# A change to a kernel

A Trainium2 kernel in raw Bass. Each change is traced through the code before it is run; then its result is given, and at the end why.

## The inputs

From the reference program:

~~~python
D_MODEL = 1024
BATCH = 1
SEQ = 256
DEPTH = 4
N_MIXERS = 3
N_A = (DEPTH + 2) // 3
N_B = (DEPTH + 1) // 3
N_C = DEPTH // 3
BLOCK = 128
N_META = 16
PAD = BLOCK - N_META
NEG = -1e30
DEEPNORM_ALPHA = (2.0 * DEPTH) ** 0.25
DEEPNORM_BETA = (8.0 * DEPTH) ** -0.25
LN_EPS = 1e-5
RMS_EPS = 1e-6
FOX_HEADS = 16
FOX_HEAD_DIM = 64
FOX_GATE_BIAS = 4.0
SWA_Q_HEADS = 16
SWA_KV_HEADS = 2
SWA_HEAD_DIM = 64
WINDOW = 128
ROPE_THETA = 500000.0
ROPE_DIM = SWA_HEAD_DIM // 4
MLA_HEADS = 16
MLA_Q_LORA = 384
MLA_KV_LORA = 256
MLA_NOPE = 64
MLA_ROPE = 32
MLA_V = 64
MLA_ROPE_THETA = 10000.0
D_FF = 2816
CONV_W = 3
kernel_name = "hybrid_fox_swa_mla_convffn_trunk"
~~~

The reference program's inputs, by name, type and shape:

~~~text
x: float32 [1, 256, 1024]
meta_tokens: float32 [16, 1024]
ln1_g: float32 [4, 1024]
ln1_b: float32 [4, 1024]
ln2_g: float32 [4, 1024]
ln2_b: float32 [4, 1024]
fox_w_in: float32 [2, 1024, 3088]
fox_b_f: float32 [2, 16]
fox_w_o: float32 [2, 1024, 1024]
swa_w_in: float32 [1, 1024, 1280]
swa_sinks: float32 [1, 16]
swa_w_o: float32 [1, 1024, 1024]
mla_w_a: float32 [1, 1024, 672]
mla_g_q: float32 [1, 384]
mla_g_kv: float32 [1, 256]
mla_w_uq: float32 [1, 384, 1536]
mla_w_ukv: float32 [1, 256, 2048]
mla_w_o: float32 [1, 1024, 1024]
ffn_w_in: float32 [4, 1024, 5632]
ffn_conv_w: float32 [4, 3, 5632]
ffn_conv_b: float32 [4, 5632]
ffn_w_out: float32 [4, 2816, 1024]
~~~

## The kernel

This version passes the check below. Parts that the changes do not touch are left out, as marked.

~~~python
from contextlib import ExitStack
import numpy as np
import concourse.bass as bass
from concourse import mybir
F32 = mybir.dt.float32
F32R = mybir.dt.float32r
ALU = mybir.AluOpType
ACT = mybir.ActivationFunctionType
P = 128
D = 1024
DC = D // P
SEQ = 256
N_META = 16
T = SEQ + N_META
DEPTH = 4
# ... lines 16 to 19 left out
HEADS = 16
HD = 64
ROPE_DIM = HD // 4
WINDOW = 128
Q_LORA, KV_LORA, MLA_ROPE = 384, 256, 32
D_FF = 2816
FC = D_FF // P
FA = 14
LAT = 8
UNIT = 8 * P
# ... lines 30 to 41 stand in the diff
class Stage:
    def __init__(self, name, panels, units, body=None):
        self.name, self.panels, self.units = name, panels, units
        self.body = body or len(panels)
        self.turns = len(panels) // self.body
        self.body_units = units // self.turns
    def new_units(self, j):
        before = {u for p in self.panels[:j] for u, _, _ in p}
        return sorted({u for u, _, _ in self.panels[j]} - before)
def whole(name, n, body=None):
    return Stage(name, [[(j, k, k) for k in range(DC)] for j in range(n)], n, body)
# ... lines 53 to 56 left out
def down(name):
    one = [(u, t, sum(DOWN_TILES[:u]) + t) for u in range(3) for t in range(DOWN_TILES[u])]
    return Stage(name, [[(3 * j + u, t, k) for u, t, k in one] for j in range(DC)], 3 * DC, 4)
MIXER = {
    "fox": [whole("v", 8, 4), whole("q", 8, 4), whole("k", 8, 4), whole("o", 8, 4)],
    "swa": [whole("v", 1), whole("k", 1), whole("q", 8, 4), whole("o", 8, 4)],
    "mla": [whole("a", 6), parts("v", 8, 2, 4), parts("q", 8, 3, 2), parts("r", 4, 3, 2),
# ... lines 64 to 66 left out
def plan():
    u = p = 0
    layers = []
    for kind in KINDS:
# ... lines 71 to 77 left out
LAYERS, N_UNITS, N_PANELS = plan()
ROPES = [sum({"fox": 0, "swa": 1 + 8, "mla": 1 + 4}[k] for k in KINDS[:a + 1]) for a in range(DEPTH)]
def const_columns():
    at, n = {}, 0
    for name, width in (
        ("ident", P), ("ones", P), ("perm_swa", P), ("perm_mla", P),
        ("mask_causal", SW), ("mask_window", SW),
        ("cos_swa", T), ("sin_swa", T), ("cos_mla", T), ("sin_mla", T),
        ("ln", DEPTH * 2 * 2 * DC), ("conv", DEPTH * 2 * FC * 4), ("sinks", HEADS),
        ("gate_b", 2), ("gate_w", 2 * DC * 16), ("rms_g", 5),
    ):
        at[name] = (n, n + width)
        n += width
    return at, n
CONST, N_CONST = const_columns()
def build_program(nc, x, weights, consts, out):
    with ExitStack() as ctx:
        def sb(name, shape, dt=F32):
            return ctx.enter_context(nc.sbuf_tensor(name, shape, dt))
        def sem(name):
            return ctx.enter_context(nc.semaphore(name))
        h = sb("h", [P, DC, T])
        h_hi = sb("h_hi", [P, DC, T], F32R)
        h_lo = sb("h_lo", [P, DC, T], F32R)
        hid_hi = sb("hid_hi", [P, FA, T], F32R)
        hid_lo = sb("hid_lo", [P, FA, T], F32R)
        with nc.sbuf_tensor("hid2", [P, 2, FC - FA, T], F32R) as hid2:
            pass
        keys = sb("keys", [P, HEADS, T])
        q_all = sb("q_all", [P, DC, T])
        q_rope = sb("q_rope", [P, 4, T])
        v_tok = sb("v_tok", [P, 3, D])
        raw = [sb(f"raw{s}", [P, UNIT]) for s in range(RING)]
        w_hi = [sb(f"w_hi{s}", [P, UNIT], F32R) for s in range(RING)]
# ... lines 112 to 120 stand in the diff
        rinv = sb("rinv", [P, 2, 3])
        y = sb("y", [P, 4, T])
        gated = sb("gated", [P, T])
        squares = sb("squares", [P, 2, T])
# ... lines 125 to 130 stand in the diff
            return cst[0:rows, a:b]
        ident, ones = c("ident"), c("ones")
        ln_par = c("ln").rearrange("p (n two k) -> p n two k", two=2, k=DC)
        conv_par = c("conv").rearrange("p (l j w) -> p l j w", l=DEPTH, w=4)
        gate_w = c("gate_w").rearrange("p (n k m) -> p n k m", n=2, k=DC)
        x_view = x.rearrange("k p t -> p k t")
# ... lines 137 to 139 left out
        panel_done, bank_free = sem("panel_done"), sem("bank_free")
        init_done = sem("init_done")
# ... lines 142 to 145 left out
        staged, scored, masked, negated = sem("staged"), sem("scored"), sem("masked"), sem("negated")
        exped, normed, transposed = sem("exped"), sem("normed"), sem("transposed")
        pt_copied, v_staged, mixed = sem("pt_copied"), sem("v_staged"), sem("mixed")
        o_hi, o_split = sem("o_hi"), sem("o_split")
        v_turned, v_copied = sem("v_turned"), sem("v_copied")
        ones_row, decay_moved = sem("ones_row"), sem("decay_moved")
        gate_done, gate_act, decay_done = sem("gate_done"), sem("gate_act"), sem("decay_done")
        swapped, roped = sem("swapped"), sem("roped")
# ... lines 154 to 158 left out
        class Own:
# ... lines 160 to 162 left out
            def turn(self, i, per, first=0):
                if not self.looping:
                    self.base += self.k
                self.i, self.per, self.k, self.looping = i, per, 0, True
                self.off = self.base - first * per
            def turned(self, turns):
                assert self.k == self.per, (self.k, self.per)
                self.base += turns * self.per
                self.k, self.looping = 0, False
            def link(self, ins):
                ins.then_inc(self.s, 1)
                self.k += 1
                value = self.i * self.per + (self.off + self.k) if self.looping else self.base + self.k
                self.eng.wait_ge(self.s, value)
        def bank(p):
            return ps[:, p % BANKS, 0:T]
        def at(buf, i):
            return buf[:, i, :] if isinstance(i, int) else \
                buf[:, bass.ds(i, 1), :].rearrange("p o t -> p (o t)")
        def turns(eng, n, emit, first=0):
# ... lines 183 to 189 left out
        def _(sp):
            sp.dma_start(h[:], x_view).then_inc(x_landed, 16)
            sp.dma_start(raw[0][:], weights[0]).then_inc(raw_landed[0], 16)
            sp.dma_start(cst[:], consts).then_inc(const_landed, 16)
            for u in range(1, RING):
                sp.dma_start(raw[u][:], weights[u]).then_inc(raw_landed[u], 16)
            def unit(u, s):
                sp.wait_ge(lo_ready, u - (RING - 1))
                src = weights[u] if isinstance(u, int) else weights[bass.ds(u, 1)].rearrange("a p n -> p (a n)")
                sp.dma_start(raw[s][:], src).then_inc(raw_landed[s], 16)
# ... lines 200 to 205 left out
            for chunk in range(DC):
                sp.wait_ge(affine_done, 8 * (2 * DEPTH - 1) + chunk + 1)
                sp.dma_start(out[chunk], h[:, chunk, N_META:T]).then_inc(out_stored, 16)
            sp.wait_ge(out_stored, 16 * DC)
        @block.tensor
        def _(pe):
            def panel(s, u0, p0, i, j, rhs, ready=None):
                pn = i * s.body + (p0 + j)
                b = bank(p0 + j)
                if not (isinstance(pn, int) and pn < BANKS):
                    pe.wait_ge(bank_free, pn - (BANKS - 1))
                tiles = s.panels[j]
                new = set(s.new_units(j))
                for n, (u, t, k) in enumerate(tiles):
                    un = i * s.body_units + (u0 + u)
                    first = u in new
# ... lines 222 to 235 left out
            def gemm(layer, name, rhs, ready=None, after=None, straight=False):
                s, u0, p0 = LAYERS[layer][name]
                def turn(i):
                    for j in range(s.body):
                        panel(s, u0, p0, i, j, rhs, ready)
                        if after is not None:
                            after(i, j)
                if straight:
                    for i in range(s.turns):
                        turn(i)
                else:
                    turns(pe, s.turns, turn)
# ... lines 248 to 251 left out
            def from_latent(first):
                return lambda k: (hid_hi[:, LAT + first + k, :], hid_lo[:, LAT + first + k, :])
# ... lines 254 to 259 left out
            n_v = [0]
            def turn_values(layer, n, stage):
                s, _, p0 = LAYERS[layer][stage]
                pe.wait_ge(bank_free, p0 + len(s.panels))
                for m in range(n):
                    b = ps[:, 4 + m % 2]
# ... lines 266 to 278 stand in the diff
                    if scoring:
# ... lines 280 to 322 stand in the diff
                for k in range(DC):
                    pe.wait_ge(squared, 8 * n + k + 1)
                    pe.matmul(ps[:, 6, 0:T], ones, squares[:, k % 2, :], start=k == 0,
                              stop=k == DC - 1).then_inc(square_used, 1)
            n_swap = [0]
            n_fox = 0
            pe.wait_ge(const_landed, 16)
            for a, kind in enumerate(KINDS):
                nr = norm_ready(2 * a)
                if kind == "fox":
                    gemm(a, "v", from_h, nr, straight=a == 0)
                    turn_values(a, 8, "v")
                    pe.wait_ge(v_copied, n_v[0])
                    gemm(a, "q", from_h)
                    for k in range(DC):
                        m = pe.matmul(ps[0:16, 6, 0:T], gate_w[:, n_fox, k, :], h[:, k, :],
                                      start=k == 0, stop=k == DC - 1)
# ... lines 340 to 344 left out
                elif kind == "swa":
# ... lines 346 to 348 left out
                    def swap(src, done):
                        pe.wait_ge(bank_free, done)
                        pe.wait_ge(roped, n_swap[0])
                        pe.matmul(ps[:, 7, 0:T], perm, src, start=True, stop=True).then_inc(swapped, 1)
# ... lines 353 to 357 left out
                    def after(i, j):
                        pe.wait_ge(bank_free, i * 4 + (pq + j + 1))
                        pe.wait_ge(roped, i * 4 + (base + j))
# ... lines 361 to 364 left out
                else:
                    perm = c("perm_mla")
                    gemm(a, "a", from_h, nr)
                    pe.wait_ge(bank_free, LAYERS[a]["a"][2] + 6)
                    pe.wait_ge(roped, n_swap[0])
                    pe.matmul(ps[:, 7, 0:T], perm, q_all[:, 5, :], start=True, stop=True).then_inc(swapped, 1)
# ... lines 371 to 378 left out
                    pe.wait_ge(v_copied, n_v[0])
                    gemm(a, "q", from_latent(0))
                    pr = LAYERS[a]["r"][2]
                    base = n_swap[0]
                    def after(i, j):
                        pe.wait_ge(bank_free, pr + j + 1)
                        pe.wait_ge(roped, base + j)
                        pe.matmul(ps[:, 7, 0:T], perm, q_rope[:, j, :], start=True, stop=True).then_inc(swapped, 1)
# ... lines 387 to 389 left out
                pe.wait_ge(v_copied, n_v[0])
                pe.wait_ge(bank_free, LAYERS[a]["o"][2])
                if ROPES[a]:
                    pe.wait_ge(roped, ROPES[a])
# ... lines 394 to 402 left out
        def _(act):
            own = Own(act, act_own)
            def split_hi(u):
# ... lines 406 to 409 left out
                act.activation(w_hi[slot][:], raw[slot][:], ACT.Copy).then_inc(hi_ready, 1)
            def units_of(layer, name, i, j):
                s, u0, _ = LAYERS[layer][name]
                for u in s.new_units(j):
                    first = u0 + u + AHEAD
                    if isinstance(i, int) and i * s.body_units + first >= N_UNITS:
                        continue
                    yield (i * s.body_units + first, first % RING,
                           i * (s.body_units // RING) + (first // RING + 1)
                           if s.turns > 1 else first // RING + 1)
            def gemm(layer, name, evac=None, links=0, straight=False):
                s, _, p0 = LAYERS[layer][name]
                def turn(i):
                    own.turn(i, links)
                    for j in range(s.body):
                        for u in units_of(layer, name, i, j):
                            split_hi(u)
                        if evac is not None:
                            evac(i, j, i * s.body + (p0 + j))
                if straight:
                    for i in range(s.turns):
                        turn(i)
                else:
                    turns(act, s.turns, turn)
                own.turned(s.turns)
            n_v = [0]
            def copy_values(n):
                for m in range(n):
                    act.wait_ge(v_turned, n_v[0] + m + 1)
                    b = ps[:, 4 + m % 2]
                    act.activation(v_tok[0:16, 2, m * P:(m + 1) * P], b[0:16, 2 * P:3 * P], ACT.Copy)
                    act.activation(v_tok[:, 0:2, m * P:(m + 1) * P],
# ... lines 442 to 482 stand in the diff
                    if outputs and j % 2 == 1:
                        act.wait_ge(mixed, hn + (h0 - 3))
# ... lines 485 to 496 stand in the diff
                    if n or k >= 2:
                        act.wait_ge(square_used, 8 * n + k - 1)
                    act.activation(squares[:, k % 2, :], h[:, k, :], ACT.Square).then_inc(squared, 1)
                act.wait_ge(square_used, 8 * n + 8)
                act.activation(rstd[:], ps[:, 6, 0:T], ACT.Sqrt, bias=eps[:, 0:1]).then_inc(std_done, 1)
                last = n == 2 * DEPTH - 1
                for k in range(DC if not last else 0):
                    act.wait_ge(rescaled, 8 * n + k + 1)
                    act.activation(h_hi[:, k, :], h[:, k, :], ACT.Identity, scale=ln_par[:, n, 0, k:k + 1],
                                   bias=ln_par[:, n, 1, k:k + 1]).then_inc(norm_hi, 1)
            act.wait_ge(x_landed, 16)
            for k in range(DC):
                act.activation(h_hi[:, k, :], h[:, k, :], ACT.Copy).then_inc(norm_hi, 1)
# ... lines 510 to 516 stand in the diff
                    gemm(a, "v", straight=a == 0)
                    copy_values(8)
                    gemm(a, "q")
                    z, mag, e, u1, lnu = (y[0:16, 0, :], y[0:16, 1, :], y[0:16, 2, :], y[0:16, 3, :], gated[0:16, :])
                    act.wait_ge(gate_done, n_fox + 1)
                    gb = CONST["gate_b"][0] + n_fox
                    bias = cst[0:16, gb:gb + 1]
                    act.activation(z, ps[0:16, 6, 0:T], ACT.Identity, bias=bias)
                    own.link(act.activation(mag, ps[0:16, 6, 0:T], ACT.Abs, bias=bias))
                    own.link(act.activation(e, mag, ACT.Exp, scale=-1.0))
                    own.link(act.activation(u1, e, ACT.Identity, bias=1.0))
# ... lines 528 to 530 left out
                elif kind == "swa":
# ... lines 532 to 535 left out
                else:
                    gemm(a, "a")
                    pa = LAYERS[a]["a"][2]
                    act.wait_ge(bank_free, pa + 5)
                    for k in range(5):
                        if k >= 4:
                            act.wait_ge(lat_sum, k - 3)
                        act.activation(y[:, k % 4, :], q_all[:, k, :], ACT.Square).then_inc(lat_sq, 1)
                    for k, (width, at_sum) in enumerate(((Q_LORA, 3), (KV_LORA, 5))):
                        act.wait_ge(lat_sum, at_sum)
                        act.activation(squares[:, k, :], ps[:, 5 + k, 0:T], ACT.Sqrt, scale=float(D) / width,
                                       bias=eps[:, 1:2]).then_inc(lat_std, 1)
                    g0 = CONST["rms_g"][0]
                    for k in range(5):
                        act.wait_ge(lat_scaled, k + 1)
                        act.activation(hid_hi[:, LAT + k, :], q_all[:, k, :], ACT.Identity,
                                       scale=cst[:, g0 + k:g0 + k + 1]).then_inc(lat_hi, 1)
                    gemm(a, "v")
                    copy_values(8)
# ... lines 555 to 563 stand in the diff
                def up(i, j, pn):
                    pr, which = j // 2, j % 2
                    s = 2 * pr + which
                    idx = i * 4 + j
                    par = conv_par[:, a]
                    col = (lambda w: par[:, idx, w:w + 1]) if isinstance(idx, int) else \
                        (lambda w: par[:, bass.ds(idx, 1), w])
                    act.wait_ge(panel_done, pn + 1)
                    act.activation(y[:, s, :], bank(LAYERS[a]["up"][2] + j), ACT.Identity,
                                   scale=col(2), bias=col(3)).then_inc(conv_begun, 1)
                    if which:
                        cn = i * 2 + (FC * a + pr)
                        act.wait_ge(bank_free, pn)
                        act.activation(y[:, s - 1, :], y[:, s - 1, :], ACT.Silu).then_inc(silu_done, 1)
                        act.wait_ge(gate_mul, cn + 1)
                        dst = up_dst[0](i, pr)
                        act.activation(dst, gated[:], ACT.Copy).then_inc(hid_hi_done, 1)
                up_dst = [None]
                s, _, p0 = LAYERS[a]["up"]
                def up_turn(i):
                    for j in range(4):
                        for u in units_of(a, "up", i, j):
                            split_hi(u)
                        up(i, j, i * 4 + (p0 + j))
                up_dst[0] = lambda i, pr: at(hid_hi, i * 2 + pr)
                turns(act, FA // 2, up_turn)
                up_dst[0] = lambda i, pr: at(hid2[:, 0], i * 2 + (pr - FA))
                turns(act, FC // 2, up_turn, first=FA // 2)
                gemm(a, "down", straight=a == DEPTH - 1)
                norm(2 * a + 1)
        @block.gpsimd
        def _(pool):
# ... lines 596 to 602 stand in the diff
                if n:
                    pool.wait_ge(mu_done, n)
                own.link(pool.memset(total[:], 0.0))
                for k in range(DC):
                    pool.wait_ge(bank_free, p0 + k + 1)
                    pool.tensor_tensor(total[:], total[:], h[:, k, :], ALU.add).then_inc(resid_added, 1)
                    pool.wait_ge(resid_added, 8 * n + k + 1)
                last = n == 2 * DEPTH - 1
                for k in range(DC):
                    if last:
                        pool.wait_ge(rescaled, 8 * n + k + 1)
                    else:
# ... lines 615 to 622 stand in the diff
                    pool.wait_ge(decay_done, n_fox + 1)
# ... lines 624 to 629 stand in the diff
        def _(dve):
            own = Own(dve, dve_own)
            copy = dve.tensor_copy
            def tt(out_, a_, b_, op):
                return dve.tensor_tensor(out_, a_, b_, op)
            def split_lo(u, slot):
                dve.wait_ge(hi_ready, u + 1)
                tt(w_lo[slot][:], raw[slot][:], w_hi[slot][:].bitcast(F32), ALU.subtract).then_inc(lo_ready, 1)
            def split_units(layer, name, i, j):
                s, u0, _ = LAYERS[layer][name]
                for u in s.new_units(j):
                    first = u0 + u + AHEAD
                    if isinstance(i, int) and i * s.body_units + first >= N_UNITS:
                        continue
                    split_lo(i * s.body_units + first, first % RING)
            def gemm(layer, name, evac, links=0, straight=False):
                s, _, p0 = LAYERS[layer][name]
                def turn(i):
                    own.turn(i, links)
                    for j in range(s.body):
                        split_units(layer, name, i, j)
                        dve.wait_ge(panel_done, i * s.body + (p0 + j + 1))
                        evac(i, j, bank(p0 + j), i * s.body + (p0 + j))
                if straight:
                    for i in range(s.turns):
                        turn(i)
                else:
                    turns(dve, s.turns, turn)
                own.turned(s.turns)
            def to_q(body):
                def evac(i, j, b, pn):
                    copy(at(q_all, i * body + j), b).then_inc(bank_free, 1)
                return evac
            def to_keys(body):
                def evac(i, j, b, pn):
                    m2 = i * (2 * body) + 2 * j
                    copy(keys_at(m2), b[0:64])
                    copy(keys_at(m2 + 1), b[64:128]).then_inc(bank_free, 1)
                return evac
            def keys_at(n):
                return at(keys, n)[0:64]
            def rope(qn, swap_no, cos, sin, dst, rows=P):
                tt(y[0:rows, 0, :], qn[0:rows], cos[0:rows], ALU.mult)
                dve.wait_ge(swapped, swap_no)
                own.link(tt(y[0:rows, 1, :], ps[0:rows, 7, 0:T], sin[0:rows], ALU.mult))
                return tt(dst, y[0:rows, 0, :], y[0:rows, 1, :], ALU.add)
            def attention(a, kind):
                h0, p0 = HEADS * a, HEADS // 2 * a
# ... lines 678 to 706 stand in the diff
                        dve.wait_ge(masked, hn + (h0 + 1))
                        if kind == "swa":
                            a0, _ = CONST["sinks"]
                            sk = cst[:, a0 + hn:a0 + hn + 1] if isinstance(hn, int) else cst[:, bass.ds(hn + a0, 1)]
                            dve.tensor_scalar(stats[:, s, 1, :], stats[:, s, 0, :], sk, -1.0,
                                              ALU.max, ALU.mult).then_inc(negated, 1)
# ... lines 713 to 732 stand in the diff
            def norm(n):
                last = n == 2 * DEPTH - 1
                dve.wait_ge(mu_done, n + 1)
                for k in range(DC):
                    tt(h[:, k, :], h[:, k, :], ps[:, 5, 0:T], ALU.subtract).then_inc(centered, 1)
                dve.wait_ge(std_done, n + 1)
                own.link(dve.reciprocal(rstd[:], rstd[:]))
                def lo_part(k):
                    dve.wait_ge(affine_done, 8 * n + k + 1)
                    tt(h_lo[:, k, :], h[:, k, :], h_hi[:, k, :].bitcast(F32), ALU.subtract).then_inc(h_ready, 1)
                for k in range(DC):
                    dve.wait_ge(squared, 8 * n + k + 1)
                    tt(h[:, k, :], h[:, k, :], rstd[:], ALU.mult).then_inc(rescaled, 1)
                    if k >= 3 and not last:
                        lo_part(k - 3)
                if not last:
                    for k in range(DC - 3, DC):
                        lo_part(k)
            for k in range(DC):
                dve.wait_ge(norm_hi, k + 1)
                tt(h_lo[:, k, :], h[:, k, :], h_hi[:, k, :].bitcast(F32), ALU.subtract).then_inc(h_ready, 1)
# ... lines 754 to 760 stand in the diff
                    if a:
                        dve.wait_ge(scored, HEADS * a)
                    dve.memset(q_aug[64:65, :, 0:T], 1.0).then_inc(ones_row, 1)
                    gemm(a, "v", to_q(4))
                    n_v += 8
                    dve.wait_ge(v_turned, n_v)
# ... lines 767 to 770 left out
                    own.link(dve.tensor_scalar(u1, u1, -1.0, None, ALU.add))
                    own.link(dve.tensor_scalar(zero, u1, 0.0, None, ALU.is_equal))
                    tt(lnu, lnu, zero, ALU.add)
                    own.link(tt(u1, u1, zero, ALU.add))
                    own.link(dve.reciprocal(u1, u1))
                    own.link(tt(lnu, lnu, u1, ALU.mult))
                    own.link(tt(lnu, lnu, e, ALU.mult))
                    own.link(dve.tensor_scalar(z, z, -1.0, 0.0, ALU.mult, ALU.max))
                    own.link(tt(lnu, lnu, z, ALU.add))
                    own.link(dve.tensor_scalar(zero, zero, 0.0, 1.0, ALU.mult, ALU.add))
                    dve.tensor_tensor_scan(mag, zero, lnu, 0.0, ALU.mult, ALU.add).then_inc(decay_done, 1)
                    gemm(a, "k", to_keys(4))
                    n_fox += 1
                elif kind == "swa":
                    cos, sin = c("cos_swa"), c("sin_swa")
                    gemm(a, "v", to_q(1))
                    n_v += 1
                    def k_evac(i, j, b, pn):
                        copy(q_rope[:, 0, :], b).then_inc(bank_free, 1)
                        dve.wait_ge(bank_free, pn + 1)
# ... lines 791 to 794 left out
                    copy(keys[0:64, 1, :], q_rope[64:128, 0, :]).then_inc(roped, 1)
                    dve.wait_ge(v_turned, n_v)
                    base = n_swap
                    def q_evac(i, j, b, pn):
                        qn = at(q_all, i * 4 + j)
                        copy(qn, b).then_inc(bank_free, 1)
                        dve.wait_ge(bank_free, pn + 1)
                        if isinstance(i, int):
                            dve.wait_ge(roped, base + i * 4 + j)
                        else:
                            dve.wait_ge(roped, i * 4 + (base + j))
                        rope(qn, i * 4 + (base + j + 1), cos, sin, qn).then_inc(roped, 1)
                    gemm(a, "q", q_evac, links=4)
                    n_swap += 8
                else:
# ... lines 810 to 813 left out
                    dve.wait_ge(bank_free, pa + 6)
# ... lines 815 to 818 left out
                    copy(keys[64:96, :, :], scores[0:32, 0, 0:T].unsqueeze(1).broadcast_to([32, HEADS, T])).then_inc(roped, 1)
                    g0 = CONST["rms_g"][0]
                    for k in range(5):
                        buf = squares[:, k // 3, :]
# ... lines 823 to 826 left out
                        tt(q_all[:, k, :], q_all[:, k, :], buf, ALU.mult).then_inc(lat_scaled, 1)
# ... lines 828 to 833 left out
                    dve.wait_ge(v_turned, n_v)
                    gemm(a, "q", to_q(8))
                    base = n_swap
                    def r_evac(i, j, b, pn):
                        qn = q_rope[:, j, :]
                        copy(qn, b).then_inc(bank_free, 1)
                        dve.wait_ge(bank_free, pn + 1)
                        dve.wait_ge(roped, base + j)
                        rope(qn, base + j + 1, cos, sin, qn).then_inc(roped, 1)
# ... lines 843 to 848 left out
                def up_turn_of(dst_lo, dst_hi):
                    def turn(i):
                        own.turn(i, 4)
                        p0 = LAYERS[a]["up"][2]
                        for j in range(4):
                            split_units(a, "up", i, j)
                            b = bank(p0 + j)
                            idx = i * 4 + j
                            par = conv_par[:, a]
                            col = (lambda w: par[:, idx, w:w + 1]) if isinstance(idx, int) else \
                                (lambda w: par[:, bass.ds(idx, 1), w])
                            yj = y[:, j, :]
                            dve.wait_ge(conv_begun, i * 4 + (2 * FC * a + j + 1))
                            own.link(dve.scalar_tensor_tensor(yj[:, 1:T], b[:, 0:T - 1], col(1), yj[:, 1:T],
                                                              ALU.mult, ALU.add))
                            dve.scalar_tensor_tensor(yj[:, 2:T], b[:, 0:T - 2], col(0), yj[:, 2:T],
                                                     ALU.mult, ALU.add).then_inc(bank_free, 1)
                            if j % 2:
                                pr = j // 2
                                cn = i * 2 + (FC * a + pr)
                                dve.wait_ge(bank_free, i * 4 + (p0 + j + 1))
                                dve.wait_ge(silu_done, cn + 1)
                                tt(gated[:], y[:, j - 1, :], yj, ALU.mult).then_inc(gate_mul, 1)
                                dve.wait_ge(hid_hi_done, cn + 1)
                                tt(dst_lo(i, pr), gated[:], dst_hi(i, pr).bitcast(F32),
                                   ALU.subtract).then_inc(hid_ready, 1)
# ... lines 875 to 877 left out
                turns(dve, FC // 2, up_turn_of(lambda i, pr: at(hid2[:, 1], i * 2 + (pr - FA)),
                                               lambda i, pr: at(hid2[:, 0], i * 2 + (pr - FA))),
                      first=FA // 2)
# ... lines 881 to 938 left out
    both = []
    for window in (T, WINDOW):
        m = np.full((P, SW), NEG, np.float32)
        for ch, (lo, hi) in enumerate(CHUNKS):
# ... lines 943 to 947 left out
def const_block(inp):
    block = np.zeros((P, N_CONST), np.float32)
    def put(name, a, rows=P):
        lo, hi = CONST[name]
# ... lines 952 to 990 left out
~~~

## The check

Each version is built for the chip and then run in the instruction-level simulator with its race detector on. The run must end, and the outputs must be finite and agree with the reference within bounds. A version can fail by a data race, a semaphore race, a deadlock, NaN or inf, wrong values, a read of memory that it has not written, or a refusal by the build. The simulator fills memory that was never written with NaN and refuses most reads of bytes that still belong to an earlier tile.

## Change 1, to the kernel above

~~~diff
--- before.py
+++ after.py
@@ -30,12 +30,13 @@
 RING = 4
 AHEAD = RING - 1
 BANKS = 4
-CHUNKS = ((0, 128), (128, 256), (256, 272))
-SCOL = (0, 128, 384, 656)
-SBANK = ((0, 0), (0, 128), (1, 0))
+CHUNKS = ((0, N_META), (N_META, N_META + P), (N_META + P, T))
+SCOL = (0, 16, 160, 432)
 SW = SCOL[3]
-PW = SCOL[2] + 3 * P
-PT1, PT2, PTW = T, T + 144, T + 144 + 16
+PCOL = (0, P, 3 * P)
+PW = PCOL[2] + T
+TAIL = T - 2 * P
+PT1, PT2, PTW = T, T + P + TAIL, T + P + 2 * TAIL
 KINDS = tuple(("fox", "swa", "mla")[i % 3] for i in range(DEPTH))
 K_ROWS = {"fox": HD + 1, "swa": HD, "mla": HD + MLA_ROPE}
 SCALE = {"fox": HD ** -0.5, "swa": HD ** -0.5, "mla": (HD + MLA_ROPE) ** -0.5}
@@ -112,9 +113,9 @@
         w_lo = [sb(f"w_lo{s}", [P, UNIT], F32R) for s in range(RING)]
         cst = sb("cst", [P, N_CONST])
         scores = sb("scores", [P, 2, SW])
-        probs = sb("probs", [P, 2, PW])
+        probs = sb("probs", [P, 4, PW])
         probs_t = sb("probs_t", [P, 2, PTW])
-        q_aug = sb("q_aug", [P, 2, 3 * P])
+        q_aug = sb("q_aug", [P, 2, T])
         v_pair = sb("v_pair", [P, 2, 3, P])
         stats = sb("stats", [P, 2, 3, 3])
         sink_exp = sb("sink_exp", [P, 2, 3])
@@ -125,6 +126,7 @@
         total = sb("total", [P, T])
         rstd = sb("rstd", [P, T])
         eps = sb("eps", [P, 2])
+        scales = sb("scales", [P, 2])
         ps = ctx.enter_context(nc.psum_tensor("ps", [P, 8, 512], F32))
         def c(name, rows=P):
             a, b = CONST[name]
@@ -266,13 +268,13 @@
                     if m >= 2:
                         pe.wait_ge(v_copied, n_v[0] + m - 1)
                     for ch in (2, 0, 1):
-                        a, e = CHUNKS[ch]
+                        a, e = ch * P, min(T, (ch + 1) * P)
                         t = pe.transpose(b[0:e - a, ch * P:(ch + 1) * P], q_all[:, m, a:e], ident)
                     t.then_inc(v_turned, 1)
                 n_v[0] += n
             def attention(a, kind):
                 rows = K_ROWS[kind]
-                h0, p0 = HEADS * a, HEADS // 2 * a
+                h0 = HEADS * a
                 def step(i, j, scoring=True, turning=True, mixing=True):
                     hn = i * 4 + j
                     looping = not isinstance(hn, int)
@@ -280,43 +282,49 @@
                         s = j % 2
                         key = hn // 8 if kind == "swa" else hn
                         pe.wait_ge(staged, hn + (h0 + 1))
-                        if looping or hn >= 2:
-                            pe.wait_ge(masked, hn + (h0 - 1))
+                        if looping or hn >= 4:
+                            pe.wait_ge(masked, hn + (h0 - 3))
                         for ch, (lo, hi) in enumerate(CHUNKS):
-                            bk, col = SBANK[ch]
-                            m = pe.matmul(ps[:, 2 * s + bk, col:col + hi], q_aug[0:rows, s, lo:lo + P],
+                            if kind == "swa":
+                                hi_q = max(hi, P)
+                            else:
+                                hi_q = hi
+                            m = pe.matmul(ps[0:hi_q - lo, j, SCOL[ch]:SCOL[ch + 1]], q_aug[0:rows, s, lo:hi_q],
                                           at(keys, key)[0:rows, 0:hi], start=True, stop=True)
                         m.then_inc(scored, 1)
                     if turning:
-                        s = j % 2
-                        pe.wait_ge(normed, hn + (h0 - 1))
-                        if looping or hn >= 4:
-                            pe.wait_ge(pt_copied, hn + (h0 - 3))
-                        b, pr = ps[:, 4 + s], probs[:, s]
-                        pe.transpose(b[:, 0:P], pr[:, 0:P], ident)
-                        pe.transpose(b[:, P:2 * P], pr[:, P:2 * P], ident)
-                        pe.transpose(b[:, PT1:PT1 + P], pr[:, 2 * P:3 * P], ident)
-                        for at_k, col in enumerate((256, PT1 + P, PT2)):
-                            c0 = SCOL[2] + at_k * P
-                            m = pe.transpose(b[:, col:col + 16], pr[0:16, c0:c0 + P], ident[0:16, 0:16])
-                        m.then_inc(transposed, 1)
+                        s = (j - 3) % 2
+                        pe.wait_ge(normed, hn + (h0 - 2))
+                        if looping or hn >= 5:
+                            pe.wait_ge(pt_copied, hn + (h0 - 4))
+                        b, pr = ps[:, 4 + s], probs[:, (j - 3) % 4]
+                        def turn(col, ch, key, keys_n=P):
+                            q = CHUNKS[ch][1] - CHUNKS[ch][0]
+                            c0 = PCOL[ch] + key
+                            return pe.transpose(b[0:keys_n, col:col + q], pr[0:q, c0:c0 + keys_n], ident[0:q, 0:q])
+                        turn(PT1 + TAIL - P, 1, P)
+                        turn(PTW - P, 2, 2 * P, TAIL)
+                        turn(0, 0, 0)
+                        turn(N_META, 1, 0)
+                        turn(N_META + P, 2, 0)
+                        turn(PT1 + TAIL, 2, P).then_inc(transposed, 1)
                     if mixing:
-                        s = (j - 3) % 2
-                        pe.wait_ge(pt_copied, hn + (h0 - 2))
-                        pe.wait_ge(v_staged, hn + (h0 - 2))
-                        o = ps[:, 6 + ((j - 3) // 2) % 2]
+                        s = (j - 4) % 2
+                        pe.wait_ge(pt_copied, hn + (h0 - 3))
+                        pe.wait_ge(v_staged, hn + (h0 - 3))
+                        o = ps[:, 6 + ((j - 4) // 2) % 2]
                         pt = probs_t[:, s]
                         pe.matmul(o[:, 0:T], v_pair[:, s, 0], pt[:, 0:T], start=s == 0, stop=False)
                         pe.matmul(o[:, P:T], v_pair[:, s, 1], pt[:, PT1:PT2], start=False, stop=False)
-                        pe.matmul(o[:, 2 * P:T], v_pair[:, s, 2], pt[:, PT2:PTW], start=False,
+                        pe.matmul(o[:, 2 * P:T], v_pair[0:TAIL, s, 2], pt[0:TAIL, PT2:PTW], start=False,
                                   stop=s == 1).then_inc(mixed, 1)
                 for j in range(4):
-                    step(0, j, turning=j >= 2, mixing=j >= 3)
+                    step(0, j, turning=j >= 3, mixing=False)
                 with pe.Fori(1, 4) as i:
                     for j in range(4):
                         step(i, j)
-                for j in range(3):
-                    step(4, j, scoring=False, turning=j < 2)
+                for j in range(4):
+                    step(4, j, scoring=False, turning=j < 3)
             def norm(n):
                 pe.wait_ge(resid_added, 8 * n + 8)
                 pe.matmul(ps[:, 5, 0:T], ones, total[:], start=True, stop=True).then_inc(mu_done, 1)
@@ -442,41 +450,31 @@
                                    b[:, 0:2 * P].rearrange("p (c n) -> p c n", c=2), ACT.Copy).then_inc(v_copied, 1)
                 n_v[0] += n
             def attention(a, kind):
-                h0, p0 = HEADS * a, HEADS // 2 * a
-                scale = SCALE[kind]
-                def step(i, j, staging=True, exping=True, copying=True, outputs=True):
+                h0 = HEADS * a
+                def step(i, j, exping=True, copying=True, outputs=True):
                     hn = i * 4 + j
                     looping = not isinstance(hn, int)
-                    if staging:
-                        s = j % 2
-                        if looping or hn >= 2:
-                            act.wait_ge(scored, hn + (h0 - 1))
-                        r = 64 * (j % 2)
-                        src = at(q_all, i * 2 + j // 2)[r:r + 64]
-                        ins = act.activation(q_aug[0:64, s, 0:T], src, ACT.Copy, scale=scale)
-                        if kind == "mla":
-                            src = at(q_rope, i)[32 * j:32 * j + 32]
-                            ins = act.activation(q_aug[64:96, s, 0:T], src, ACT.Copy, scale=scale)
-                        ins.then_inc(staged, 1)
                     if copying:
                         s = (j - 3) % 2
                         act.wait_ge(transposed, hn + (h0 - 2))
                         if looping or hn >= 5:
                             act.wait_ge(mixed, hn + (h0 - 4))
-                        act.activation(probs_t[:, s, :], ps[:, 4 + s, 0:PTW], ACT.Copy).then_inc(pt_copied, 1)
+                        act.activation(probs_t[:, s, 0:PT2], ps[:, 4 + s, 0:PT2], ACT.Copy)
+                        act.activation(probs_t[0:TAIL, s, PT2:PTW], ps[0:TAIL, 4 + s, PT2:PTW],
+                                       ACT.Copy).then_inc(pt_copied, 1)
                     if exping:
-                        s = (j - 1) % 2
-                        act.wait_ge(negated, hn + h0)
-                        if looping or hn >= 3:
-                            act.wait_ge(transposed, hn + (h0 - 2))
+                        s = j % 2
+                        act.wait_ge(negated, hn + (h0 + 1))
+                        if looping or hn >= 4:
+                            act.wait_ge(transposed, hn + (h0 - 3))
                         if kind == "swa":
-                            h1 = hn - 1
                             a0, _ = CONST["sinks"]
-                            sk = cst[:, a0 + h1:a0 + h1 + 1] if isinstance(h1, int) else cst[:, bass.ds(h1 + a0, 1)]
+                            sk = cst[:, a0 + hn:a0 + hn + 1] if isinstance(hn, int) else cst[:, bass.ds(hn + a0, 1)]
                             act.activation(sink_exp[:, s, :], stats[:, s, 1, :], ACT.Exp, bias=sk)
                         for ch, (lo, hi) in enumerate(CHUNKS):
-                            r, cols = hi - lo, slice(SCOL[ch], SCOL[ch + 1])
-                            ins = act.activation(probs[0:r, s, cols], scores[0:r, s, cols], ACT.Exp,
+                            r = hi - lo
+                            ins = act.activation(probs[0:r, j, PCOL[ch]:PCOL[ch] + hi],
+                                                 scores[0:r, s, SCOL[ch]:SCOL[ch + 1]], ACT.Exp,
                                                  bias=stats[0:r, s, 1, ch:ch + 1],
                                                  accum_out=stats[0:r, s, 2, ch:ch + 1])
                         ins.then_inc(exped, 1)
@@ -485,12 +483,12 @@
                         act.activation(at(hid_hi, i * 2 + (j - 5) // 2), ps[:, 6 + ((j - 5) // 2) % 2, 0:T],
                                        ACT.Copy).then_inc(o_hi, 1)
                 for j in range(4):
-                    step(0, j, exping=j >= 1, copying=j >= 3, outputs=False)
+                    step(0, j, copying=j >= 3, outputs=False)
                 with act.Fori(1, 4) as i:
                     for j in range(4):
                         step(i, j)
                 for j in range(4):
-                    step(4, j, staging=False, exping=j < 1, copying=j < 3)
+                    step(4, j, exping=False, copying=j < 3)
             def norm(n):
                 for k in range(DC):
                     act.wait_ge(centered, 8 * n + k + 1)
@@ -510,7 +508,7 @@
             for u in range(AHEAD):
                 split_hi((u, u, 1))
             act.wait_ge(const_landed, 16)
-            act.wait_ge(init_done, 7)
+            act.wait_ge(init_done, 8)
             n_fox = 0
             for a, kind in enumerate(KINDS):
                 if kind == "fox":
@@ -555,9 +553,6 @@
                     gemm(a, "q")
                     gemm(a, "r")
                     gemm(a, "k")
-                act.wait_ge(bank_free, LAYERS[a]["o"][2])
-                if ROPES[a]:
-                    act.wait_ge(roped, ROPES[a])
                 attention(a, kind)
                 gemm(a, "o")
                 norm(2 * a)
@@ -596,7 +591,9 @@
             own = Own(pool, pool_own)
             pool.memset(eps[:, 0:1], LN_EPS).then_inc(init_done, 1)
             pool.memset(eps[:, 1:2], RMS_EPS).then_inc(init_done, 1)
-            for buf, value in ((stats, 1.0), (v_tok, 0.0), (probs, 0.0), (q_aug, 0.0), (v_pair, 0.0)):
+            pool.memset(scales[:, 0:1], SCALE["fox"]).then_inc(init_done, 1)
+            pool.memset(scales[:, 1:2], SCALE["mla"]).then_inc(init_done, 1)
+            for buf, value in ((stats, 1.0), (v_tok, 0.0), (probs, 0.0), (v_pair, 0.0)):
                 pool.memset(buf[:], value).then_inc(init_done, 1)
             def norm(n, stage):
                 _, _, p0 = LAYERS[n // 2][stage]
@@ -615,8 +612,47 @@
                         pool.wait_ge(norm_hi, 8 * (n + 1) + k + 1)
                     pool.tensor_scalar(h[:, k, :], h[:, k, :], ln_par[:, n, 0, k:k + 1],
                                        ln_par[:, n, 1, k:k + 1], ALU.mult, ALU.add).then_inc(affine_done, 1)
+            def attention(a, kind):
+                h0 = HEADS * a
+                n = 1 if kind == "mla" else 0
+                scale = scales[:, n:n + 1].broadcast_to([P, T])
+                def step(i, j, queries=True, values=True):
+                    hn = i * 4 + j
+                    looping = not isinstance(hn, int)
+                    if queries:
+                        s = j % 2
+                        if looping or hn >= 2:
+                            pool.wait_ge(scored, hn + (h0 - 1))
+                        if looping or hn >= 3:
+                            pool.wait_ge(v_staged, hn + (h0 - 2))
+                        r = 64 * (j % 2)
+                        src = at(q_all, i * 2 + j // 2)[r:r + 64]
+                        ins = pool.tensor_tensor(q_aug[0:64, s, :], src, scale[r:r + 64], ALU.mult)
+                        if kind == "mla":
+                            src = at(q_rope, i)[32 * j:32 * j + 32]
+                            own.link(ins)
+                            ins = pool.tensor_tensor(q_aug[64:96, s, :], src, scale[32 * j:32 * j + 32], ALU.mult)
+                        ins.then_inc(staged, 1)
+                        pool.wait_ge(staged, hn + (h0 + 1))
+                    if values:
+                        s = j % 2
+                        if looping or hn >= 4:
+                            pool.wait_ge(mixed, hn + (h0 - 3))
+                        col = ((hn - 2) // 8 if kind == "swa" else hn - 2) * HD
+                        src = v_tok[:, :, col:col + HD] if isinstance(col, int) else v_tok[:, :, bass.ds(col, HD)]
+                        pool.tensor_copy(v_pair[:, s, :, s * HD:(s + 1) * HD], src).then_inc(v_staged, 1)
+                for j in range(4):
+                    step(0, j, values=j >= 2)
+                with pool.Fori(1, 4) as i:
+                    own.turn(i, 4 if kind == "mla" else 0, first=1)
+                    for j in range(4):
+                        step(i, j)
+                own.turned(3)
+                for j in range(2):
+                    step(4, j, queries=False)
             n_fox = 0
-            pool.wait_ge(init_done, 7)
+            n_v = 0
+            pool.wait_ge(init_done, 8)
             pool.wait_ge(const_landed, 16)
             for a, kind in enumerate(KINDS):
                 if kind == "fox":
@@ -624,6 +660,12 @@
                     pool.dma_start(keys[64:65, :, :], y[0:16, 1, :]).then_inc(decay_moved, 16)
                     pool.wait_ge(decay_moved, 16 * (n_fox + 1))
                     n_fox += 1
+                n_v += 1 if kind == "swa" else DC
+                pool.wait_ge(bank_free, LAYERS[a]["o"][2])
+                pool.wait_ge(v_copied, n_v)
+                if ROPES[a]:
+                    pool.wait_ge(roped, ROPES[a])
+                attention(a, kind)
                 norm(2 * a, "o")
                 norm(2 * a + 1, "down")
         @block.vector
@@ -678,29 +720,15 @@
                 mask = c("mask_window" if kind == "swa" else "mask_causal")
                 def step(i, j, masking=True, norming=True, splitting=True):
                     hn = i * 4 + j
-                    s = j % 2
+                    looping = not isinstance(hn, int)
                     if masking:
+                        s = j % 2
                         dve.wait_ge(scored, hn + (h0 + 1))
-                    if norming:
-                        dve.wait_ge(exped, hn + (h0 - 1))
-                        if kind == "swa":
-                            own.link(tt(stats[:, s, 2, :], stats[:, s, 2, :], sink_exp[:, s, :], ALU.add))
-                        own.link(dve.reciprocal(rinv[:, s, :], stats[:, s, 2, :]))
-                        for ch, (lo, hi) in enumerate(CHUNKS):
-                            pr = probs[0:hi - lo, s, SCOL[ch]:SCOL[ch + 1]]
-                            ins = dve.tensor_scalar(pr, pr, rinv[0:hi - lo, s, ch:ch + 1], None, ALU.mult)
-                        ins.then_inc(normed, 1)
-                        col = ((hn - 2) // 8 if kind == "swa" else hn - 2) * HD
-                        src = v_tok[:, :, col:col + HD] if isinstance(col, int) else v_tok[:, :, bass.ds(col, HD)]
-                        if not masking:
-                            dve.wait_ge(mixed, hn + (h0 - 3))
-                        copy(v_pair[:, s, :, s * HD:(s + 1) * HD], src).then_inc(v_staged, 1)
-                    if masking:
+                        dve.memset(stats[:, s, 2, :], 1.0)
                         for ch, (lo, hi) in enumerate(CHUNKS):
                             r, cols = hi - lo, slice(SCOL[ch], SCOL[ch + 1])
-                            bk, col = SBANK[ch]
                             ins = dve.tensor_tensor_reduce(
-                                out=scores[0:r, s, cols], in0=ps[0:r, 2 * s + bk, col:col + hi],
+                                out=scores[0:r, s, cols], in0=ps[0:r, j, cols],
                                 in1=mask[0:r, cols], scale=1.0, scalar=-3.0e38, op0=ALU.add, op1=ALU.max,
                                 accum_out=stats[0:r, s, 0, ch:ch + 1])
                         ins.then_inc(masked, 1)
@@ -713,20 +741,30 @@
                         else:
                             dve.tensor_scalar(stats[:, s, 1, :], stats[:, s, 0, :], -1.0, None,
                                               ALU.mult).then_inc(negated, 1)
+                    if norming:
+                        s = (j - 1) % 2
+                        dve.wait_ge(exped, hn + h0)
+                        if kind == "swa":
+                            own.link(tt(stats[:, s, 2, :], stats[:, s, 2, :], sink_exp[:, s, :], ALU.add))
+                        own.link(dve.reciprocal(rinv[:, s, :], stats[:, s, 2, :]))
+                        for ch, (lo, hi) in enumerate(CHUNKS):
+                            pr = probs[0:hi - lo, (j - 1) % 4, PCOL[ch]:PCOL[ch] + hi]
+                            ins = dve.tensor_scalar(pr, pr, rinv[0:hi - lo, s, ch:ch + 1], None, ALU.mult)
+                        ins.then_inc(normed, 1)
                     if splitting and j % 2 == 1:
                         pair = i * 2 + (j - 5) // 2
                         dve.wait_ge(o_hi, pair + (p0 + 1))
                         tt(at(hid_lo, pair), ps[:, 6 + ((j - 5) // 2) % 2, 0:T],
                            at(hid_hi, pair).bitcast(F32), ALU.subtract).then_inc(o_split, 1)
                 for j in range(4):
-                    step(0, j, norming=j >= 2, splitting=False)
+                    step(0, j, norming=j >= 1, splitting=False)
                 with dve.Fori(1, 4) as i:
                     own.turn(i, 8 if kind == "swa" else 4, first=1)
                     for j in range(4):
                         step(i, j)
                 own.turned(3)
                 for j in range(4):
-                    step(4, j, masking=False, norming=j < 2)
+                    step(4, j, masking=False, norming=j < 1)
             def residual(i, j, b, pn, body=4):
                 hk = at(h, i * body + j)
                 dve.scalar_tensor_tensor(hk, hk, ALPHA, b, ALU.mult, ALU.add).then_inc(bank_free, 1)
@@ -754,7 +792,7 @@
             for u in range(AHEAD):
                 split_lo(u, u)
             dve.wait_ge(const_landed, 16)
-            dve.wait_ge(init_done, 7)
+            dve.wait_ge(init_done, 8)
             n_fox, n_swap, n_v = 0, 0, 0
             for a, kind in enumerate(KINDS):
                 if kind == "fox":
~~~

### Trace

1. The hunks in order.
 - Constants: CHUNKS becomes (0,16),(16,144),(144,272); SCOL (0,16,160,432); SW 432; PCOL (0,128,384); PW 656; TAIL 16; PT1 272, PT2 416, PTW 432. SBANK goes.
 - Buffers: `probs` gets 4 slots, `q_aug` is T wide, `scales` [P,2] is new.
 - PE `turn_values`: literal 128-token chunks.
 - PE attention: scores in bank j, transposes three heads behind in banks 4/5, mixing four behind in banks 6/7.
 - ACT: staging removed, exp of head hn instead of hn-1, probs_t copied in two parts, `bank_free`/`roped` waits removed.
 - Pool: `scales` memsets, `q_aug` memset removed, `init_done` 8, new attention (queries, values) and its waits.
 - DVE: memset of `stats[:, s, 2, :]`, norming one head behind after masking, v_pair copy removed.

2. Space, per partition: probs 2·768·4 = 6144 to 4·656·4 = 10496 (+4352); scores 5248 to 3456 (-1792); q_aug 3072 to 2176 (-896); two masks in cst -1792; scales +8. The net is -120 bytes. In PSUM, 432 columns fit a 512-column bank.

3. Initial memsets: eps 2, scales 2, stats, v_tok, probs, v_pair: 8 increments. ACT, Pool and DVE wait for 8. Is q_aug read unwritten now that its memset is gone? PE reads `q_aug[0:rows, s, lo:hi_q]` with hi_q at most 272. Rows 0:64 are written over all T by Pool, rows 64:96 by Pool for mla, row 64 for fox by `dve.memset(q_aug[64:65, :, 0:T], 1.0)`. Each kind's rows are covered.

4. Scores. Widths are 16, 144, 272, equal to hi, ending at 432. Three start=True matmuls share a bank; the Trainium skill's PSUM page says that the start clears written-bits and not data, and each is a complete group in its own columns, so nothing is lost. For swa, ch0 writes 128 rows from q columns 0:128, all written. Reuse: head 4 into bank 0 waits masked >= 1, head 0. Head 15 waits masked >= 12, head 11, also bank 3. GEMMs use banks 0..3 too: `pe.wait_ge(bank_free, LAYERS[a]["o"][2])` precedes, and the last mixing depends through pt_copied, normed and exped on every mask before "o" starts.

5. Transposes for one head. Columns 160:288 take ch1 keys 128..255; queries 128..143 land at 272:288 = PT1. Then rows 0:16 of 304:432 take ch2 keys 256..271; queries 256..271 land at 416:432 = PT2. Then 0:16, 16:144, 144:272 (overwriting the junk at 160:272) and 288:416 (overwriting 304:416). Overlapping writes are all TensorE, whose PSUM writes land in issue order per the skill. Final content: keys 0..127 for 272 queries, keys 128..255 for queries 128..271, keys 256..271 for queries 256..271. That matches the three mixing matmuls, with K = 16 in the third.

6. Does a transpose read unset probs? ch0 reads columns 0:128 though exp writes 0:16; ch1 reads 128:384 though exp writes 128:272. The rest is the initial zero, and no slot layout ever writes there. ch2 reads 384:656, fully written. ACT copies 0:416 on all rows and 416:432 on rows 0:16, exactly what PE wrote.

7. Slots on PE. hn=3 turns head 0: normed >= 1. hn=4 turns head 1 and mixes head 0: pt_copied >= 1, v_staged >= 1. hn=9 turns head 6 into slot 1-(9%2)=0, waiting pt_copied >= 5, head 4, the previous user of that slot. Tail: hn=16,17,18 turn 13,14,15; hn=16..19 mix 12..15. Counts reach 16.

8. Output banks: can head 4 (pair 2, bank 6) overwrite pair 0 before DVE has split it? PE mixes head 4 at hn=8. At DVE hn=5, normed for head 4 is issued before the split of pair 0, so that alone would not order it. But PE hn=8 first turns head 5, waiting normed >= 6, which DVE issues at hn=6, after the split. ScalarE and VectorE queues are strict FIFO per the skill, and the split's own wait on o_hi covers ACT's read. At the end, head 14 at hn=18 follows normed 16 from DVE hn=16; pair 5 is split at hn=15. Closed.

9. DVE stats. At hn the memset of stats[s,2] follows norming of head hn-2 at hn-1, which waited for exped and linked the reciprocal. Later ACT accumulates after `negated >= hn+1`, issued after the memset. The masked wait also orders the memset before DVE's own next use. Rows past 16 in ch0 hold 1.0, so reciprocals and sink exps stay finite. Scores slot s at hn was last read by exp hn-2, waited at hn-1. Links are 1 or 2 per head, 4 or 8 per loop trip; the outside trips hold 3 heads and 1: 3+12+1 = 16.

10. ACT: probs[j] for head hn waits transposed >= hn-3, head hn-4. probs_t slot for head hn-3 waits mixed >= hn-4, head hn-5. sink_exp of hn-2 was consumed by DVE before negated hn+1. Heads copied: 0 at hn=3 to 15 at hn=18. Outputs at odd hn 5..19 wait mixed hn-3, pair by pair to 16. With ACT's `bank_free`/`roped` waits gone, its attention work still sits behind scored and negated, which follow PE's own waits.

11. Pool operands: SBUF only, so the no-PSUM rule holds. The two inputs start at the same partition (r, or 32j); 64 rows start at 0 or 64, 32 rows at a multiple of 32. scales is written by Pool and guarded by init_done 8. q_aug slot at hn waits scored >= hn-1, head hn-2. For mla the first multiply is linked and waited, so staged on the second covers both; 4 links per trip match `own.turn(i, 4 ...)`, and `own.turned(3)` adds 12. The skill warns that Pool's cores are not ordered by program order; each step waits staged, and v_staged before later queries.

12. Values: v_tok needs v_copied; Pool's count is 8, 9, 17, 25, matching the copy_values calls of 8, 1, 8, 8. Slot reuse waits mixed >= hn-3, head hn-4, same parity. At hn=2,3 of a new layer the preceding layer's readers are complete through `bank_free`. q_all and q_rope are guarded by bank_free and ROPES.

13. Cycle test at hn=5: Pool queries need scored 4 and v_staged 3 (Pool hn=4, which needs mixed 1). PE hn=4 needs staged 5, issued before Pool's values at hn=4. ACT hn=5 needs transposed 3 (PE hn=5), then negated 6, then mixed 2; DVE issues negated before waiting exped 5 and o_hi 1. PE's mixing of head 1 needs pt_copied 2 from ACT hn=4. Each edge points back. In the tail, Pool hn=16 needs mixed 13, from PE hn=16, needing v_staged 13 from hn=14. No cycle.

14. Masks are filled in left-out lines from CHUNKS; the printed loop enumerates CHUNKS, SW wide. The fill cannot be checked further, but the old SCOL widths also equalled hi.

15. No fault survives. The riskiest access is PE's overwrite of banks 6/7, closed by `pe.wait_ge(normed, hn + (h0 - 2))` standing before mixing. The forecast is a pass, with residual doubt over unseen mask lines and Pool's operand forms.

Verdict before the run: it passes the check (chance of passing: 85 in 100).

### Result

The version passed the check.

## Why change 1 passed

A near version failed with a data race:

~~~text
RaceCondition: Serialization hazard (Pool instruction with Q7 core 0 reading SBUF partitions 64-79 then Pool instruction with Q7 core 4 reading SBUF partitions 64-79): the earlier instruction is Pool instruction #14 and engine Pool is only synchronized with Pool instructions through #13 when the current instruction issues; two Q7 cores both reading, or both writing, the same 16 SBUF partitions at the same time can corrupt data and hang the Pool engine (seen on trn2 hardware). Make the Pool engine wait for the earlier instruction's completion before it issues the current one.
Earlier instruction:
[cut]
~~~

From that version to this one (the hunks that bear on the fault; 7 others are left out):

~~~diff
--- before.py
+++ after.py
@@ -616,11 +624,15 @@
                         if looping or hn >= 2:
                             pool.wait_ge(scored, hn + (h0 - 1))
+                        if looping or hn >= 3:
+                            pool.wait_ge(v_staged, hn + (h0 - 2))
                         r = 64 * (j % 2)
                         src = at(q_all, i * 2 + j // 2)[r:r + 64]
-                        ins = pool.tensor_scalar(q_aug[0:64, s, :], src, scale, None, ALU.mult)
+                        ins = pool.tensor_tensor(q_aug[0:64, s, :], src, scale[r:r + 64], ALU.mult)
                         if kind == "mla":
                             src = at(q_rope, i)[32 * j:32 * j + 32]
-                            ins = pool.tensor_scalar(q_aug[64:96, s, :], src, scale, None, ALU.mult)
+                            own.link(ins)
+                            ins = pool.tensor_tensor(q_aug[64:96, s, :], src, scale[32 * j:32 * j + 32], ALU.mult)
                         ins.then_inc(staged, 1)
+                        pool.wait_ge(staged, hn + (h0 + 1))
                     if values:
                         s = j % 2
@@ -633,11 +645,13 @@
                     step(0, j, values=j >= 2)
                 with pool.Fori(1, 4) as i:
+                    own.turn(i, 4 if kind == "mla" else 0, first=1)
                     for j in range(4):
                         step(i, j)
+                own.turned(3)
                 for j in range(2):
                     step(4, j, queries=False)
             n_fox = 0
             n_v = 0
-            pool.wait_ge(init_done, 6)
+            pool.wait_ge(init_done, 8)
             pool.wait_ge(const_landed, 16)
             for a, kind in enumerate(KINDS):
~~~

The change moves query scaling and the `v_pair` copy to Pool, and that is where it could break most easily. For odd `j`, `src = at(q_all, i * 2 + j // 2)[r:r + 64]` starts at partition 64, so Q7 core 0 reads partitions 64-79. The copy of `v_tok[:, :, col:col + HD]` starts at partition 0, so core 4 reads those same partitions.

The rule comes from the message: two cores both reading, or both writing, the same 16 partitions need a completion wait between their instructions. The GPSIMD page of the Trainium skill says that consecutive Pool instructions are no barrier between cores, and asks for a wait only where one core reads what another wrote.

The near version had no such wait, and its message shows core 0 and then core 4 on 64-79. The pair is likely an odd head's multiply and a later value copy, since #14 is not named.

Here `pool.wait_ge(staged, hn + (h0 + 1))` completes the multiply before the copy. In the other direction `pool.wait_ge(v_staged, hn + (h0 - 2))` holds the next multiply until the preceding copy, head hn-3, is done. For mla `own.link(ins)` separates the two multiplies, four links per loop trip. Before the change Pool ran neither instruction: ACT scaled the queries and DVE copied the values.

The simulator pass settles nothing about the chip.

The trace in hindsight. The forecast was right. Step 11 decided it: it noted that program order does not order the Q7 cores and named both waits, though not that an operand starting at 64 puts core 0 on core 4's partitions. Step 15 ranked banks 6/7 as riskiest instead.

One false phrase, step 11: "each step waits staged". The wait is under `if queries:`, so 16 of the 18 steps per layer have it; the two with `queries=False` issue only copies starting at partition 0.

The other steps' counts recompute, among them -120 bytes, eight `init_done` increments and v_copied 8, 9, 17, 25. Step 14 rested on the left-out mask fill and step 12 partly on the left-out `copy_values(1)` call; the pass settles both, and the doubt over Pool's operand forms.

To carry over. When work with operands starting at different partitions moves onto Pool, count the Q7 cores from each operand's start and check that a completion wait separates any two instructions that put different cores on the same 16 partitions, in both orders around the loop.
